# Expert weight stream of the MoE layer: two chunks per DMA from chunk 80 on, with a table-driven ring of places and interleaved gate/up rows

A Trainium2 kernel in raw Bass, reviewed for correctness before it was run.

## The reference

~~~python
import math
import jax, jax.numpy as jnp
from jax import lax
import numpy as np
D_MODEL = 1024
BATCH = 1
SEQ = 256
DEPTH = 2
HEAD_DIM = 64
MOBA_HEADS = 8
DSA_HEADS = 8
MOBA_BLOCK = 256
MOBA_TOPK = 3
MOBA_QCHUNK = 32
DSA_TOPK = 256
DSA_QBLOCK = 128
IDX_HEADS = 4
IDX_DIM = 64
REL_BUCKETS = 32
REL_MAX_DIST = 1024
MLA_HEADS = 16
MLA_Q_RANK = 384
MLA_KV_RANK = 256
MLA_NOPE = 64
MLA_ROPE = 32
MLA_V = 64
MLA_QK = MLA_NOPE + MLA_ROPE
MLA_QBLOCK = 128
ROPE_BASE = 10000.0
D_FF_DENSE = 2816
N_EXPERTS = 8
TOP_K = 2
D_FF_EXPERT = 3584
EPS = 1e-6
EVEN_IN_SIZES = [MOBA_HEADS * HEAD_DIM] * 3 + [DSA_HEADS * HEAD_DIM] * 3 + [IDX_HEADS * IDX_DIM, IDX_DIM, IDX_HEADS]
D_IN_EVEN = sum(EVEN_IN_SIZES)
ODD_IN_SIZES = [MLA_Q_RANK, MLA_KV_RANK, MLA_ROPE]
D_IN_ODD = sum(ODD_IN_SIZES)
kernel_name = "hybrid_moba_dsa_mla_moe"
def _split(a, sizes):
    return jnp.split(a, [int(s) for s in np.cumsum(sizes)[:-1]], axis=-1)
def rmsnorm(x, g):
    xf = x.astype(jnp.float32)
    y = xf * lax.rsqrt(jnp.mean(xf * xf, axis=-1, keepdims=True) + EPS)
    return (y * g.astype(jnp.float32)).astype(x.dtype)
def rel_bucket(dist):
    n = jnp.maximum(dist, 0)
    max_exact = REL_BUCKETS // 2
    nf = jnp.maximum(n, 1).astype(jnp.float32)
    large = max_exact + (jnp.log(nf / max_exact) / math.log(REL_MAX_DIST / max_exact)
                         * (REL_BUCKETS - max_exact)).astype(jnp.int32)
    large = jnp.minimum(large, REL_BUCKETS - 1)
    return jnp.where(n < max_exact, n, large)
def moba_attention(q, k, v, rel_bias_h):
    B, S, H, Dh = q.shape
    nb = -(-S // MOBA_BLOCK)
    S_pad = nb * MOBA_BLOCK
    pad = S_pad - S
    to_bhsd = lambda a: jnp.pad(a, ((0, 0), (0, pad), (0, 0), (0, 0))).transpose(0, 2, 1, 3)
    qh, kh, vh = to_bhsd(q), to_bhsd(k), to_bhsd(v)
    kb = kh.reshape(B, H, nb, MOBA_BLOCK, Dh)
    vb = vh.reshape(B, H, nb, MOBA_BLOCK, Dh)
    kmean = jnp.mean(kb.astype(jnp.float32), axis=3)
    n_sel = min(MOBA_TOPK, nb - 1)
    scale = Dh ** -0.5
    bias_t = rel_bias_h.T.astype(jnp.float32)
    head_ix = jnp.arange(H)[None, :, None, None, None]
    gather_blocks = jax.vmap(jax.vmap(lambda a, i: a[i]))
    def chunk(c):
        t0 = c * MOBA_QCHUNK
        tq = t0 + jnp.arange(MOBA_QCHUNK)
        qc = lax.dynamic_slice_in_dim(qh, t0, MOBA_QCHUNK, axis=2)
        blk = t0 // MOBA_BLOCK
        k_own = lax.dynamic_index_in_dim(kb, blk, axis=2, keepdims=False)
        v_own = lax.dynamic_index_in_dim(vb, blk, axis=2, keepdims=False)
        s_own = blk * MOBA_BLOCK + jnp.arange(MOBA_BLOCK)
        lo = jnp.einsum('bhqd,bhkd->bhqk', qc, k_own, preferred_element_type=jnp.float32) * scale
        lo = lo + rel_bias_h.astype(jnp.float32)[rel_bucket(tq[:, None] - s_own[None, :])].transpose(2, 0, 1)[None]
        lo = jnp.where(s_own[None, :] <= tq[:, None], lo, -jnp.inf)
        if n_sel > 0:
            gate = jnp.einsum('bhqd,bhnd->bhqn', qc.astype(jnp.float32), kmean)
            gate = jnp.where(jnp.arange(nb) < blk, gate, -jnp.inf)
            g_val, sel = lax.top_k(gate, n_sel)
            valid = jnp.isfinite(g_val)
            k_sel = gather_blocks(kb, sel)
            v_sel = gather_blocks(vb, sel)
            s_sel = sel[..., None] * MOBA_BLOCK + jnp.arange(MOBA_BLOCK)
            ls = jnp.einsum('bhqd,bhqnkd->bhqnk', qc, k_sel, preferred_element_type=jnp.float32) * scale
            ls = ls + bias_t[head_ix, rel_bucket(tq[None, None, :, None, None] - s_sel)]
            ls = jnp.where(valid[..., None], ls, -jnp.inf)
            ls = ls.reshape(B, H, MOBA_QCHUNK, n_sel * MOBA_BLOCK)
            p = jax.nn.softmax(jnp.concatenate([lo, ls], axis=-1), axis=-1).astype(v.dtype)
            p_own, p_sel = p[..., :MOBA_BLOCK], p[..., MOBA_BLOCK:].reshape(B, H, MOBA_QCHUNK, n_sel, MOBA_BLOCK)
            return (jnp.einsum('bhqk,bhkd->bhqd', p_own, v_own)
                    + jnp.einsum('bhqnk,bhqnkd->bhqd', p_sel, v_sel))
        p = jax.nn.softmax(lo, axis=-1).astype(v.dtype)
        return jnp.einsum('bhqk,bhkd->bhqd', p, v_own)
    out = lax.map(chunk, jnp.arange(S_pad // MOBA_QCHUNK))
    return out.transpose(1, 0, 3, 2, 4).reshape(B, S_pad, H, Dh)[:, :S]
def dsa_attention(q, k, v, iq, ik, iw, rel_bias_h):
    B, S, H, Dh = q.shape
    n_keep = min(DSA_TOPK, S // 4)
    pos = jnp.arange(S)
    scale = Dh ** -0.5
    idx_scale = (IDX_DIM ** -0.5) * (IDX_HEADS ** -0.5)
    ikf = ik.astype(jnp.float32)
    bias = rel_bias_h.astype(jnp.float32)
    gather_keys = jax.vmap(lambda a, i: a[i])
    def block(c):
        t0 = c * DSA_QBLOCK
        tq = t0 + jnp.arange(DSA_QBLOCK)
        qc = lax.dynamic_slice_in_dim(q, t0, DSA_QBLOCK, axis=1)
        iqc = lax.dynamic_slice_in_dim(iq, t0, DSA_QBLOCK, axis=1).astype(jnp.float32)
        iwc = lax.dynamic_slice_in_dim(iw, t0, DSA_QBLOCK, axis=1).astype(jnp.float32)
        rel = jax.nn.relu(jnp.einsum('bqhd,bsd->bqhs', iqc, ikf))
        score = jnp.einsum('bqh,bqhs->bqs', iwc, rel) * idx_scale
        score = jnp.where(pos[None, None, :] <= tq[None, :, None], score, -jnp.inf)
        s_val, s_idx = lax.top_k(score, n_keep)
        valid = jnp.isfinite(s_val)
        k_sel = gather_keys(k, s_idx)
        v_sel = gather_keys(v, s_idx)
        lg = jnp.einsum('bqhd,bqkhd->bhqk', qc, k_sel, preferred_element_type=jnp.float32) * scale
        lg = lg + bias[rel_bucket(tq[None, :, None] - s_idx)].transpose(0, 3, 1, 2)
        lg = jnp.where(valid[:, None], lg, -jnp.inf)
        p = jax.nn.softmax(lg, axis=-1).astype(v.dtype)
        return jnp.einsum('bhqk,bqkhd->bqhd', p, v_sel)
    out = lax.map(block, jnp.arange(S // DSA_QBLOCK))
    return out.transpose(1, 0, 2, 3, 4).reshape(B, S, H, Dh)
def rope(x, pos):
    half = x.shape[-1] // 2
    freqs = ROPE_BASE ** (-jnp.arange(half, dtype=jnp.float32) / half)
    ang = pos.astype(jnp.float32)[:, None] * freqs
    cos, sin = jnp.cos(ang)[:, None, :], jnp.sin(ang)[:, None, :]
    xf = x.astype(jnp.float32)
    x1, x2 = xf[..., :half], xf[..., half:]
    return jnp.concatenate([x1 * cos - x2 * sin, x1 * sin + x2 * cos], axis=-1).astype(x.dtype)
def causal_attention_blocks(q, k, v):
    B, S, H, D = q.shape
    scale = D ** -0.5
    pos = jnp.arange(S)
    def block(c):
        t0 = c * MLA_QBLOCK
        tq = t0 + jnp.arange(MLA_QBLOCK)
        qc = lax.dynamic_slice_in_dim(q, t0, MLA_QBLOCK, axis=1)
        lg = jnp.einsum('bqhd,bshd->bhqs', qc, k, preferred_element_type=jnp.float32) * scale
        lg = jnp.where(pos[None, :] <= tq[:, None], lg, -jnp.inf)
        p = jax.nn.softmax(lg, axis=-1).astype(v.dtype)
        return jnp.einsum('bhqs,bshd->bqhd', p, v)
    out = lax.map(block, jnp.arange(S // MLA_QBLOCK))
    return out.transpose(1, 0, 2, 3, 4).reshape(B, S, H, v.shape[-1])
def sparse_mixers(h, w_in, moba_q_norm, moba_k_norm, dsa_q_norm, dsa_k_norm, rel_bias, w_out):
    B, S, _ = h.shape
    mq, mk, mv, dq, dk, dv, iq, ik, iw = _split(h @ w_in, EVEN_IN_SIZES)
    heads = lambda a, n: a.reshape(B, S, n, HEAD_DIM)
    mq = rmsnorm(heads(mq, MOBA_HEADS), moba_q_norm)
    mk = rmsnorm(heads(mk, MOBA_HEADS), moba_k_norm)
    dq = rmsnorm(heads(dq, DSA_HEADS), dsa_q_norm)
    dk = rmsnorm(heads(dk, DSA_HEADS), dsa_k_norm)
    a = moba_attention(mq, mk, heads(mv, MOBA_HEADS), rel_bias[:, :MOBA_HEADS])
    b = dsa_attention(dq, dk, heads(dv, DSA_HEADS), iq.reshape(B, S, IDX_HEADS, IDX_DIM), ik, iw,
                      rel_bias[:, MOBA_HEADS:])
    o = jnp.concatenate([a.reshape(B, S, -1), b.reshape(B, S, -1)], axis=-1)
    return o @ w_out
def mla_mixer(h, w_in, q_a_norm, kv_a_norm, w_uq, w_ukv, q_norm, k_norm, w_out):
    B, S, _ = h.shape
    pos = jnp.arange(S)
    cq, ckv, k_pe = _split(h @ w_in, ODD_IN_SIZES)
    q = (rmsnorm(cq, q_a_norm) @ w_uq).reshape(B, S, MLA_HEADS, MLA_QK)
    kv = (rmsnorm(ckv, kv_a_norm) @ w_ukv).reshape(B, S, MLA_HEADS, MLA_NOPE + MLA_V)
    k_nope, v = kv[..., :MLA_NOPE], kv[..., MLA_NOPE:]
    k = jnp.concatenate([k_nope, jnp.broadcast_to(k_pe[:, :, None, :], (B, S, MLA_HEADS, MLA_ROPE))], axis=-1)
    q = rmsnorm(q, q_norm)
    k = rmsnorm(k, k_norm)
    q = jnp.concatenate([q[..., :MLA_NOPE], rope(q[..., MLA_NOPE:], pos)], axis=-1)
    k = jnp.concatenate([k[..., :MLA_NOPE], rope(k[..., MLA_NOPE:], pos)], axis=-1)
    o = causal_attention_blocks(q, k, v)
    return o.reshape(B, S, MLA_HEADS * MLA_V) @ w_out
def swiglu(h, w_gate, w_up, w_down):
    return (jax.nn.silu(h @ w_gate) * (h @ w_up)) @ w_down
def moe_swiglu(h, w_router, b_router, w_gate, w_up, w_down):
    B, S, D = h.shape
    ht = h.reshape(B * S, D)
    logits = (ht @ w_router).astype(jnp.float32) + b_router.astype(jnp.float32)
    top_val, top_idx = lax.top_k(logits, TOP_K)
    gates = jax.nn.softmax(top_val, axis=-1)
    combine = jnp.sum(jax.nn.one_hot(top_idx, N_EXPERTS, dtype=jnp.float32) * gates[..., None], axis=1)
    y = jnp.zeros_like(ht)
    for e in range(N_EXPERTS):
        y = y + combine[:, e:e + 1].astype(h.dtype) * swiglu(ht, w_gate[e], w_up[e], w_down[e])
    return y.reshape(B, S, D)
def setup_inputs(seed: int = 0) -> dict:
    key = jax.random.key(seed)
    ks = iter(jax.random.split(key, 40))
    f32 = jnp.float32
    def w(shape, fan_in):
        return jax.random.normal(next(ks), shape, f32) * (fan_in ** -0.5)
    def gain(shape):
        return 1.0 + 0.1 * jax.random.normal(next(ks), shape, f32)
    NE = (DEPTH + 1) // 2
    NO = DEPTH // 2
    return {
        "x": jax.random.normal(next(ks), (BATCH, SEQ, D_MODEL), f32),
        "rel_bias": 0.5 * jax.random.normal(next(ks), (REL_BUCKETS, MOBA_HEADS + DSA_HEADS), f32),
        "mix_norm_e": gain((NE, D_MODEL)),
        "w_in_e": w((NE, D_MODEL, D_IN_EVEN), D_MODEL),
        "moba_q_norm": gain((NE, HEAD_DIM)),
        "moba_k_norm": gain((NE, HEAD_DIM)),
        "dsa_q_norm": gain((NE, HEAD_DIM)),
        "dsa_k_norm": gain((NE, HEAD_DIM)),
        "w_out_e": w((NE, (MOBA_HEADS + DSA_HEADS) * HEAD_DIM, D_MODEL), (MOBA_HEADS + DSA_HEADS) * HEAD_DIM),
        "ffn_norm_e": gain((NE, D_MODEL)),
        "w_gate_e": w((NE, D_MODEL, D_FF_DENSE), D_MODEL),
        "w_up_e": w((NE, D_MODEL, D_FF_DENSE), D_MODEL),
        "w_down_e": w((NE, D_FF_DENSE, D_MODEL), D_FF_DENSE),
        "mix_norm_o": gain((NO, D_MODEL)),
        "w_in_o": w((NO, D_MODEL, D_IN_ODD), D_MODEL),
        "q_a_norm": gain((NO, MLA_Q_RANK)),
        "kv_a_norm": gain((NO, MLA_KV_RANK)),
        "w_uq": w((NO, MLA_Q_RANK, MLA_HEADS * MLA_QK), MLA_Q_RANK),
        "w_ukv": w((NO, MLA_KV_RANK, MLA_HEADS * (MLA_NOPE + MLA_V)), MLA_KV_RANK),
        "mla_q_norm": gain((NO, MLA_QK)),
        "mla_k_norm": gain((NO, MLA_QK)),
        "w_out_o": w((NO, MLA_HEADS * MLA_V, D_MODEL), MLA_HEADS * MLA_V),
        "ffn_norm_o": gain((NO, D_MODEL)),
        "w_router": w((NO, D_MODEL, N_EXPERTS), D_MODEL),
        "b_router": 0.01 * jax.random.normal(next(ks), (NO, N_EXPERTS), f32),
        "w_gate_o": w((NO, N_EXPERTS, D_MODEL, D_FF_EXPERT), D_MODEL),
        "w_up_o": w((NO, N_EXPERTS, D_MODEL, D_FF_EXPERT), D_MODEL),
        "w_down_o": w((NO, N_EXPERTS, D_FF_EXPERT, D_MODEL), D_FF_EXPERT),
    }
def reference(x, rel_bias, mix_norm_e, w_in_e, moba_q_norm, moba_k_norm, dsa_q_norm, dsa_k_norm,
              w_out_e, ffn_norm_e, w_gate_e, w_up_e, w_down_e, mix_norm_o, w_in_o, q_a_norm, kv_a_norm,
              w_uq, w_ukv, mla_q_norm, mla_k_norm, w_out_o, ffn_norm_o, w_router, b_router,
              w_gate_o, w_up_o, w_down_o):
    for layer in range(DEPTH):
        i = layer // 2
        if layer % 2 == 0:
            h = rmsnorm(x, mix_norm_e[i])
            x = x + sparse_mixers(h, w_in_e[i], moba_q_norm[i], moba_k_norm[i], dsa_q_norm[i],
                                  dsa_k_norm[i], rel_bias, w_out_e[i])
            h = rmsnorm(x, ffn_norm_e[i])
            x = x + swiglu(h, w_gate_e[i], w_up_e[i], w_down_e[i])
        else:
            h = rmsnorm(x, mix_norm_o[i])
            x = x + mla_mixer(h, w_in_o[i], q_a_norm[i], kv_a_norm[i], w_uq[i], w_ukv[i],
                              mla_q_norm[i], mla_k_norm[i], w_out_o[i])
            h = rmsnorm(x, ffn_norm_o[i])
            x = x + moe_swiglu(h, w_router[i], b_router[i], w_gate_o[i], w_up_o[i], w_down_o[i])
    return x
_drawn_inputs = setup_inputs
def setup_inputs(seed=0):
    import zlib
    import numpy as np
    out = dict(_drawn_inputs(seed))
    spreads = {}
    factors = {}
    for name, (base, spread) in spreads.items():
        noise = np.random.default_rng([zlib.crc32(name.encode()), seed]).standard_normal(out[name].shape)
        drawn = base * np.exp(spread * noise) if base else spread * noise
        out[name] = __import__('jax').numpy.asarray(drawn.astype(out[name].dtype))
    for name, factor in factors.items():
        out[name] = (out[name] * factor).astype(out[name].dtype)
    return out
~~~

## The kernel before

This version passed the check below.

Parts that the change does not touch are left out, as marked.

~~~python
import concourse.bass as bass
from concourse import mybir
from contextlib import ExitStack
P = 128
S = 256
TT = S // P
D = 1024
DC = D // P
HD = 64
NH = 16
IDXH = 4
BUCKETS = 32
FFD = 2816
QR, KVR, ROPE = 384, 256, 32
QKD = 96
NE = 8
FFE = 3584
DSA_KEEP = 64
EPS = 1e-6
MASKED = -1e30
TAKEN = -3e38
K_ID, K_IOTA, K_TRI, K_ONES = 0, 128, 256, 384
K_MASK = 512
K_COS, K_SIN = 896, 928
K_LOW = 960
K_ALL = 1024
LOG = 384
RAW = 7
STG = 6
LEAD = 3
CW = 2048
NT = 512
G_MIX_E, G_FFN_E, G_MIX_O, G_FFN_O, G_QA, G_KVA, G_HEAD, G_MLA, G_ROWS = 0, 8, 16, 24, 32, 35, 37, 41, 43
IDXW = IDXH * HD + HD + IDXH
FF_TILES = -(-FFD // NT)
FE_TILES = FFE // NT
HALF = P // 2
PAIRS = NE // 2
EW = FFE
PAIR_CHUNKS = 48
PHASES = ((False, "g"), (False, "u"), (True, "g"), (True, "u"), (False, "d"), (True, "d"))
SG, SU, DOWN, SMALL_DOWNS = 16, 24, 32, 40
E_PLACES = 11
Q = P // 4
QW = EW // 4
QB = QW // P
L_TILES, S_TILES = 3, 2
L_CAP, S_CAP = L_TILES * Q, S_TILES * Q
X_CAP = L_CAP + S_CAP
YC = D // 4
SPARES = NE + PAIRS
SPARE_DOWN = 4 * FE_TILES
SPARE_CHUNKS = SPARE_DOWN + FFE // P // 2
SPARE_PICK_AT = 16
GROUPS = 4
LG0 = 5
GH = NH // GROUPS
def hybrid_trunk(nc, x, rel_bias, mix_norm_e, w_in_e, moba_q_norm, moba_k_norm, dsa_q_norm,
                 dsa_k_norm, w_out_e, ffn_norm_e, w_gate_e, w_up_e, w_down_e, mix_norm_o, w_in_o,
                 q_a_norm, kv_a_norm, w_uq, w_ukv, mla_q_norm, mla_k_norm, w_out_o, ffn_norm_o,
                 w_router, b_router, w_gate_o, w_up_o, w_down_o, consts, buckets, out):
    f32, f32r, i32 = mybir.dt.float32, mybir.dt.float32r, mybir.dt.int32
    ALU, ACT, AX = mybir.AluOpType, mybir.ActivationFunctionType, mybir.AxisListType
    def rows(w, r0, k, c0, n):
        return w[0][r0:r0 + k * P, c0:c0 + n].rearrange("(k p) n -> p k n", p=P)
    chunks = []
    def plan(aps):
        first = len(chunks)
        chunks.extend(aps)
        return first
    IN_TILES = [(6 * NT, IDXW)] + [(n * NT, NT) for n in range(6)]
    IN_TURN = [0, 1, 2, None, 3, 4, None]
    C_IN = plan([rows(w_in_e, kh * 512, 4, c, n) for c, n in IN_TILES for kh in range(2)])
    C_OUTE = plan([rows(w_out_e, kh * 512, 4, n * NT, NT) for kh in range(2) for n in range(2)])
    FF_W = [min(NT, FFD - j * NT) for j in range(FF_TILES)]
    C_FF = plan([rows((w_gate_e, w_up_e)[u], kh * 512, 4, j * NT, FF_W[j]) for j in range(FF_TILES)
                 for u, kh in (((0, 0), (0, 1), (1, 0), (1, 1)) if j else ((0, 0), (1, 0), (0, 1), (1, 1)))])
    C_FD = plan([rows(w_down_e, q * 256, 2, 0, D) for q in range(FFD // 256)])
    LAT = [(0, QR), (QR, KVR + ROPE)]
    C_LAT = plan([rows(w_in_o, kh * 512, 4, c, n) for c, n in LAT for kh in range(2)])
    C_HEADS = plan([a for g in range(GROUPS) for a in
                    (rows(w_uq, 0, 3, g * GH * QKD, GH * QKD), rows(w_ukv, 0, 2, g * GH * P, GH * P))])
    C_OUTO = plan([rows(w_out_o, kh * 512, 4, n * NT, NT) for n in range(2) for kh in range(2)])
    C_ROUTE = plan([rows(w_router, 0, DC, 0, NE)])
    C_MOE = len(chunks)
    with ExitStack() as ctx:
        sems = {}
        def sem(name):
            if name not in sems:
                sems[name] = ctx.enter_context(nc.semaphore(name))
            return sems[name]
        def sb(name, shape, dt=f32):
            return ctx.enter_context(nc.sbuf_tensor(name, shape, dt))
# ... lines 94 to 96 left out
        a_lo = sb("a_lo", [P, DC, S], f32r)
        assert nc.sbuf_base == raw_at + 4 * 8 * EW
        places_raw = nc.alloc_sbuf_tensor_at("places_raw", [P, 8, EW], f32, offset=raw_at)
        X = sb("X", [P, TT, D])
        a_hi = sb("a_hi", [P, DC, S], f32r)
# ... lines 102 to 119 left out
        base = nc.sbuf_base - 4 * arena_words
        def place(at, name, shape, dt=f32):
            n = 1
            for v in shape[1:]:
                n *= v
            assert at + n <= arena_words, (name, at + n)
            return nc.alloc_sbuf_tensor_at(name, shape, dt, offset=base + 4 * at), at + n
        xn, z = place(0, "xn", [P, TT, D])
        v0, _ = place(0, "v0", [P, TT, NH * HD])
        qT0, z = place(z, "qT0", [P, 8, S])
# ... lines 130 to 168 left out
        EB = FFE // P - DC
# ... lines 170 to 183 left out
        back_s, z = place(z, "back_s", [P, S_TILES, S])
        places, z2 = place(z, "places", [P, 3, EW])
        xT, z1 = place(z + 2 * EW, "xT", [P, DC, S])
        ffg, _ = place(z1, "ffg", [P, D])
        junk, _ = place(z2, "junk", [P, TT, NT])
        xe = nc.alloc_sbuf_tensor_at("xe", [P, DC, X_CAP], f32, offset=a_hi_at)
        back_l = nc.alloc_sbuf_tensor_at("back_l", [P, L_TILES, S], f32, offset=a_hi_at + 4 * DC * X_CAP)
        xpick = cst[:, K_MASK:K_MASK + TT * X_CAP].rearrange("p (t s) -> p t s", t=TT)
        rt_last = nm[:, :, :].rearrange("p a b -> p (a b)")
        wr = cst[:, K_COS:K_COS + DC * NE].rearrange("p (k n) -> p k n", k=DC)
        PS = ctx.enter_context(nc.psum_tensor("PS", [P, 8, NT], f32))
        bias_dram = nc.dram_tensor("bias_scratch", [16, LOG], f32)
        raw_full = [sem(f"raw_full{i}") for i in range(RAW)]
        ex_full = [sem(f"ex_full{i}") for i in range(E_PLACES)]
        hi_done, lo_done, mm_done = sem("hi_done"), sem("lo_done"), sem("mm_done")
        FB0 = [sum(w // 256 for w in FF_W[:j]) for j in range(FF_TILES + 1)]
        def hi_slot(c):
            return RAW + (c + 3) % STG
        def is_split(c):
            return not C_HEADS <= c < C_OUTO
        def parts_done(c):
            return sum(is_split(d) for d in range(c + 1))
        H_MOE, L_MOE = parts_done(C_OUTO + 3), parts_done(C_ROUTE)
        freed = {}
        for c in range(C_MOE):
            freed[c % RAW] = c + 1
            if c != C_ROUTE:
                freed[hi_slot(c)] = c + 1
        RING = ([places_raw[:, i, :] for i in (0, 4)] + [places[:, i, :] for i in (0, 1)]
                + [places_raw[:, i, :] for i in (1, 5, 2, 6, 7, 3)] + [places[:, 2, :]])
        def spanned(i):
            return [s for s in range(RAW + STG) if s * CW < (i + 1) * EW and (s + 1) * CW > i * EW]
        FREED = {n: max(freed[s] for s in spanned(i)) for n, i in ((0, 0), (1, 4), (4, 1), (5, 5), (6, 2), (7, 6), (8, 7), (9, 3))}
        def place_of(n):
            return RING[n % E_PLACES]
        def landed(n):
            return ex_full[n % E_PLACES], 16 * (n // E_PLACES + 1)
        def before(n):
            m = n - E_PLACES
            return m + 1 if m % PAIR_CHUNKS >= DOWN and m % 2 == 0 else m
        LAST = PAIRS * PAIR_CHUNKS - 1
        LAST_AT = NT + D
        LARGE_GATE, LARGE_UP, LARGE_DOWN = (2, 4, 0), (6, 2, 4), (0, 1, 6)
        SMALL_GATE, SMALL_UP, SMALL_DOWN = (0, 6), (2, 4), (7, 5)
        FIRST_GATHER, GATHER, GATHER_S0 = (4, 5), (2, 3, 4), 6
        GATHERED = ((0, 3), (3, 6), (6, 8))
        PICKS = ((2, 0), (2, S), (3, 0), (4, 0), (4, S))
        BACK_L, BACK_S, LAST_BACK = (0, 1, 2, 3), (2, 3, 4, 5), (0, 1, 2, 3)
        def two_banks(b):
            return PS[:, b:b + 2, :].rearrange("p a n -> p (a n)")[:, 0:QW]
        def e_block(f, low=False):
            if f < EB:
                return (e_lo0 if low else e_hi0)[:, f, :]
            return (a_lo if low else a_hi)[:, f - EB, P:2 * P]
        def e_four(t_tile, b, low=False):
            f = 16 * t_tile + 4 * b
            if f < EB:
                return (e_lo0 if low else e_hi0)[:, f:f + 4, :]
            return (a_lo if low else a_hi)[:, f - EB:f - EB + 4, P:2 * P]
        def turned_blocks(e, T, j):
            f0, n = 16 * T, E_BLOCKS[T]
            return e[:, f0:f0 + 4 * n, j * Q:(j + 1) * Q].rearrange("p (g b) i -> p b g i", b=n)
        def turned_bank(bank, T):
            n = E_BLOCKS[T]
            return PS[:, bank, 0:n * P].rearrange("p (b g i) -> p b g i", b=n, i=Q)
        def spare_gate_bank(u):
            return 2 + u % 2 if u < FE_TILES - 1 else 4
        def spare_up_bank(u):
            return u % 2 if u < FE_TILES - 1 else 5
        def gates_at(u):
# ... lines 254 to 258 left out
        M_SPARE = C_MOE + PAIRS * PAIR_CHUNKS
        F_SPARE = [16 * len(range(i, C_MOE, RAW)) for i in range(RAW)]
        H_SPARE, L_SPARE = H_MOE, L_MOE
        SPARE_BACK = (6, 7, 4, 5)
        def logits_of(h):
            return lg[:, h % LG0, :] if h % LG0 < 4 else lg_last[:, :]
        TURN_AT, EVAC_AT, LAST_TURNS, LAST_EVACS = 1, 0, (4, 6), (5, 7)
        TURN_DVE = (0, 1, 2)
        FFG_AT = 8
        def turn_group_bank(h):
            return (2 if h >= GH * (GROUPS - 1) else 6) + h % 2
        def turn_bank(m, half):
            return (4, 6, 4, 0, 2)[m] + half
        N_GAINS = 5
        block = ctx.enter_context(nc.Block())
        @block.sync
        def _(sp):
            for c, src in enumerate(chunks):
                if c < 2:
                    cols = slice(c * NT, (c + 1) * NT)
                    sp.dma_start(X[:, :, cols], x[0].rearrange("(t p) d -> p t d", p=P)[:, :, cols])\
                        .then_inc(sem(f"x_in{c}"), 16)
                if c == 2:
                    sp.dma_start(cst[:, P:K_ALL], consts[:, P:K_ALL]).then_inc(sem("cst_in"), 16)
                    sp.dma_start(bias_in[:, 0:LOG], buckets).then_inc(sem("buckets_in"), 16)
                    sp.dma_start(bias_in[0:BUCKETS, LOG:LOG + 16], rel_bias).then_inc(sem("buckets_in"), 16)
                if c >= RAW:
                    sp.wait_ge(mm_done, c - RAW + 1)
                k, n = src.shape[1], src.shape[2]
                sp.dma_start(raw[:, c % RAW, 0:k * n].rearrange("p (k n) -> p k n", k=k), src)\
                    .then_inc(raw_full[c % RAW], 16)
            def expert_chunk(p, k, e):
                n = p * PAIR_CHUNKS + k
                at = k % 8
                if n >= E_PLACES:
                    sp.wait_ge(mm_done, C_MOE + before(n) + 1)
                if k >= DOWN:
                    rows_g = w_down_o[0][bass.ds(e, 1), at // 2 * QW:(at // 2 + 1) * QW, :]
                    src = rows_g.rearrange("a (p k) n -> p a (k n)", p=P)[:, :, at % 2 * EW:(at % 2 + 1) * EW]
                else:
                    src = (w_gate_o if PHASES[k // 8][1] == "g" else w_up_o)[0][bass.ds(e, 1), at * P:(at + 1) * P, :]\
                        .rearrange("a p n -> p a n")
                dst = place_of(n).rearrange("p (a n) -> p a n", a=1)
                if n == LAST:
                    sp.dma_start(dst[:, :, 0:LAST_AT], src[:, :, 0:LAST_AT]).then_inc(landed(n)[0], 16)
                    sp.dma_start(dst[:, :, LAST_AT:EW], src[:, :, LAST_AT:EW]).then_inc(sem("last_full"), 16)
                else:
                    sp.dma_start(dst, src).then_inc(landed(n)[0], 16)
            def order_of(p):
                return sp.value_load(order[0:1, bass.ds(p, 1)], min_val=0, max_val=NE - 1)
            def pair_weights(p, k0, large_e, small_e):
                for k in range(k0, PAIR_CHUNKS):
                    expert_chunk(p, k, small_e if PHASES[k // 8][0] else large_e)
            for n in range(E_PLACES - 1):
                if n == 2:
                    sp.wait_ge(sem("at_olo"), NH)
                if n in FREED:
                    sp.wait_ge(mm_done, FREED[n])
                expert_chunk(0, n, 0)
            sp.wait_ge(sem("hn_set"), 2)
            sp.wait_ge(mm_done, C_ROUTE + 1)
            for n in range(E_PLACES - 1, SG):
                expert_chunk(0, n, 0)
            sp.wait_ge(sem("order_set"), 1)
            pair_weights(0, SG, 0, order_of(PAIRS))
            for p in range(1, PAIRS):
                pair_weights(p, 0, order_of(p), order_of(p + PAIRS))
            def spare_chunk(i, k, e):
                slot = k % RAW
                sp.wait_ge(mm_done, M_SPARE + k - RAW + 1 + i * SPARE_CHUNKS)
                if k < SPARE_DOWN - 4:
                    w = (w_gate_o, w_up_o)[k // 4 % 2]
                    src = w[0][bass.ds(e, 1), (k % 4) * 256:(k % 4) * 256 + 256, (k // 8) * D:(k // 8 + 1) * D]
                elif k < SPARE_DOWN:
                    w = (w_gate_o, w_up_o)[k // 2 % 2]
                    src = w[0][bass.ds(e, 1), (k % 2) * 512:(k % 2) * 512 + 512, FFE - NT:FFE]
                else:
                    q = k - SPARE_DOWN
                    src = w_down_o[0][bass.ds(e, 1), q * 256:(q + 1) * 256, :]
                if k < SPARE_DOWN:
                    src = src.rearrange("a (k p) n -> p (a k) n", p=P)
                else:
                    src = src.rearrange("a (p k) n -> p (a k) n", p=P)
                sp.dma_start(raw[:, slot, :].rearrange("p (k n) -> p k n", k=src.shape[1]), src)\
                    .then_inc(raw_full[slot], 16)
            sp.wait_ge(sem("need_set"), 1)
            most = sp.value_load(need[0:1, SPARES:SPARES + 1], min_val=-S, max_val=S)
            with sp.If(most > 0):
                sp.wait_ge(sem("moe_add"), 8 * PAIRS)
                with sp.Fori(0, SPARES) as e:
                    tokens = sp.value_load(need[0:1, bass.ds(e, 1)], min_val=-S, max_val=S)
                    with sp.If(tokens > 0):
                        expert = sp.value_load(order[0:1, bass.ds(e, 1)], min_val=0, max_val=NE - 1)
                        for k in range(SPARE_CHUNKS):
                            spare_chunk(e, k, expert)
# ... lines 354 to 358 left out
            for g in range(4):
                cols = slice(g * YC, (g + 1) * YC)
                sp.wait_ge(sem("moe_add"), 8 * PAIRS - 3 + g)
                sp.dma_start(out[0].rearrange("(t p) d -> p t d", p=P)[:, :, cols], X[:, :, cols]).then_inc(sem("stored"), 16)
            sp.wait_ge(sem("stored"), 4 * 16)
        @block.scalar
        def _(act):
            nsplit = [0]
            def split(c):
                assert nsplit[0] == c
                nsplit[0] += 1
                if c == C_ROUTE or not is_split(c):
                    return
                act.wait_ge(raw_full[c % RAW], 16 * (c // RAW + 1))
# ... lines 373 to 386 left out
            def norm_squares(q, half):
# ... lines 388 to 391 left out
                cols = slice(half * NT, (half + 1) * NT)
                if q == 3 and half:
                    act.wait_ge(sem("norm_ss"), 4 * q + 2)
                for t in range(TT):
                    nc.scalar.activation(junk[:, t, :] if q == 3 else xn[:, t, cols], X[:, t, cols], ACT.Square,
                                         accum_out=nst[:, q, 2 * half + t:2 * half + t + 1]).then_inc(sem("norm_ss"), 1)
            def norm_root(q):
# ... lines 399 to 421 left out
            def heads(h0, n, logits, probs_t):
                for s in range(n + 4):
# ... lines 424 to 430 left out
                    if s < n:
# ... lines 432 to 435 left out
                        nc.scalar.activation(logits[:, h % 4, P:LOG], logits[:, h % 4, P:LOG], ACT.Exp,
                                             bias=nm[:, h, 1:2], accum_out=rs[:, h, 1:2]).then_inc(sem("at_exp"), 1)
                    if s >= 4 and (h0 + s - 4) % 2:
                        h = h0 + s - 4
                        act.wait_ge(sem("at_pv"), h + 1)
# ... lines 441 to 577 left out
            split_to(C_LAT + 4)
            def lat_evac(ds):
                for d in ds:
                    bank, off = ((4, 0), (4, S), (5, 0), (6, 0), (6, S))[d]
# ... lines 582 to 655 left out
            def large_silu(p, j):
                act.wait_ge(mm_done, C_MOE + p * PAIR_CHUNKS + 8)
                nc.scalar.activation(e_l[:, j, :], two_banks(LARGE_GATE[j]), ACT.Silu).then_inc(sem("l_silu"), 1)
            def large_turned(p, j):
                act.wait_ge(sem("l_tr"), 3 * p + j + 1)
                nc.scalar.activation(e_l[:, j, :], two_banks(LARGE_UP[j]), ACT.Copy).then_inc(sem("l_ev"), 1)
            def small_silu(p, j):
                act.wait_ge(mm_done, C_MOE + p * PAIR_CHUNKS + SU)
                nc.scalar.activation(e_s[:, j, :], two_banks(SMALL_GATE[j]), ACT.Silu).then_inc(sem("s_silu"), 1)
            def small_turned(p, j):
                act.wait_ge(sem("s_tr"), 2 * p + j + 1)
                nc.scalar.activation(e_s[:, j, :], two_banks(SMALL_UP[j]), ACT.Copy).then_inc(sem("s_ev"), 1)
            def large_result(p):
                act.wait_ge(mm_done, C_MOE + p * PAIR_CHUNKS + SMALL_DOWNS)
                for j in range(L_TILES):
                    nc.scalar.activation(y_l[:, j, :], PS[:, LARGE_DOWN[j], 0:YC], ACT.Copy).then_inc(sem("l_y"), 1)
            def small_result(p):
                act.wait_ge(mm_done, C_MOE + (p + 1) * PAIR_CHUNKS)
                nc.scalar.activation(y_s[:, 0, :], PS[:, SMALL_DOWN[0], 0:YC], ACT.Copy).then_inc(sem("s_y0"), 1)
            def pair(p, follow):
# ... lines 676 to 726 left out
            with act.If(most > 0):
                act.wait_ge(sem("moe_add"), 8 * PAIRS)
                with act.Fori(0, SPARES) as e:
                    tokens = act.value_load(need[0:1, bass.ds(e, 1)], min_val=-S, max_val=S)
# ... lines 731 to 740 left out
        def _(dve):
# ... lines 742 to 1079 left out
            TH = TT * GH
# ... lines 1081 to 1158 left out
            R = lambda k: rt[:, k, 0:TT * NE].rearrange("p (t e) -> p t e", t=TT)
            F = lambda k: rt[:, k, :].rearrange("p (t e f) -> p t e f", t=TT, e=NE)
# ... lines 1161 to 1177 left out
            FAR = 1000.0
# ... lines 1179 to 1184 left out
            def by_size():
# ... lines 1186 to 1205 left out
                nc.vector.tensor_copy(order[:, 0:NE], row(4)[0:1, :])
                nc.vector.tensor_copy(order[:, NE:SPARES], row(4)[0:1, 0:PAIRS]).then_inc(sem("order_set"), 1)
                over = rt[0:1, 8, 5 * NE:5 * NE + SPARES]
                nc.vector.tensor_scalar(over[:, 0:PAIRS], row(3)[0:1, 0:PAIRS], -float(L_CAP), None, ALU.add)
# ... lines 1210 to 1234 left out
            def gather_picks(p, large, small):
# ... lines 1236 to 1242 left out
                ins.then_inc(sem("moe_pick"), 1)
            def gated_picks(dst, e, c, n, done):
                slots = [P, P // n, n]
                for t in range(TT):
# ... lines 1247 to 1277 left out
            def large_mul(p, j):
                dve.wait_ge(sem("l_silu"), 3 * p + j + 1)
                dve.wait_ge(mm_done, C_MOE + p * PAIR_CHUNKS + SG)
                nc.vector.tensor_tensor(e_l[:, j, :], two_banks(LARGE_UP[j]), e_l[:, j, :], ALU.mult).then_inc(sem("l_mul"), 1)
            def small_mul(p, j):
                dve.wait_ge(sem("s_silu"), 2 * p + j + 1)
                dve.wait_ge(mm_done, C_MOE + p * PAIR_CHUNKS + DOWN)
                nc.vector.tensor_tensor(e_s[:, j, :], two_banks(SMALL_UP[j]), e_s[:, j, :], ALU.mult).then_inc(sem("s_mul"), 1)
            def small_result(p):
                dve.wait_ge(mm_done, C_MOE + (p + 1) * PAIR_CHUNKS)
                nc.vector.tensor_copy(y_s[:, 1, :], PS[:, SMALL_DOWN[1], 0:YC]).then_inc(sem("s_y1"), 1)
            def pair(p, follow):
# ... lines 1290 to 1378 left out
        def _(pool):
# ... lines 1380 to 1388 left out
            for m, src in enumerate((mla_q_norm, mla_k_norm)):
                pool.dma_start(grow[G_MLA + m:G_MLA + m + 1, :].rearrange("r (a n) -> r a n", a=2),
                               src[:, 0:64].unsqueeze(1).to_broadcast([1, 2, 64])).then_inc(sem("rows_in"), 16)
            for m, src in enumerate((moba_q_norm, moba_k_norm, dsa_q_norm, dsa_k_norm)):
                pool.dma_start(grow[G_HEAD + m:G_HEAD + m + 1, :].rearrange("r (a n) -> r a n", a=2),
                               src.unsqueeze(1).to_broadcast([1, 2, HD])).then_inc(sem("rows_in"), 16)
            pool.wait_ge(sem("brow_set"), 1)
            pool.dma_start(bias_dram[:, :], brow[:, :]).then_inc(sem("bias_out"), 16)
# ... lines 1397 to 1407 left out
        def _(pe):
            def high(dst, xh, xl, wh, first):
                nc.tensor.matmul(dst, xh, wh, start=first, stop=False)
                nc.tensor.matmul(dst, xl, wh, start=False, stop=False)
            def low(dst, xh, wl, last):
                return nc.tensor.matmul(dst, xh, wl, start=False, stop=last)
            def chunk(c, kn, n, body):
                pe.wait_ge(hi_done, parts_done(c))
                hi = w_r[:, hi_slot(c), 0:kn * n].rearrange("p (k n) -> p k n", k=kn)
                lo = w_r[:, c % RAW, 0:kn * n].rearrange("p (k n) -> p k n", k=kn)
                body(hi, lo, lambda: pe.wait_ge(lo_done, parts_done(c))).then_inc(mm_done, 1)
            def part(c, first, last, k0, kn, n, bank, xh=a_hi, xl=a_lo, norm=None, amid=None):
                def body(hi, lo, low_ready):
# ... lines 1421 to 1666 left out
            for q in range(FFD // 256):
                pe.wait_ge(sem("ff_lo"), q + 1)
                def body(hi, lo, low_ready):
                    for half in range(2):
# ... lines 1671 to 1678 left out
                        for t in range(TT):
                            for k in range(2):
                                f = 2 * q + k
                                ins = low(PS[:, 2 * half + t, :], act_hi[:, f, t * P:(t + 1) * P], lo[:, k, cols],
                                          f == FFD // P - 1)
                        if half == 0 and q == FFD // 256 - 1:
                            ins.then_inc(sem("down_half"), 1)
                    return ins
# ... lines 1687 to 1693 left out
            project(C_LAT + 2, 2, 4, LAT[1][1], 2)
            def turn_lat(ds):
                for d in ds:
                    bank, off = ((4, 0), (4, S), (5, 0), (6, 0), (6, S))[d]
                    for t in range(TT):
# ... lines 1699 to 1739 left out
            pe.wait_ge(sem("item_read"), 2 * (GROUPS - 1))
            pe.wait_ge(sem("v_read"), GROUPS - 1)
            heads(NH, NH, lambda h, t: qkT[0:QKD, h - NH, t * P:(t + 1) * P],
                  lambda h: qkT[0:QKD, h - NH, S:2 * S],
                  lambda h, t: v1[:, t, (h - NH) * 64:(h - NH + 1) * 64], pT1)
            pe.wait_ge(sem("at_olo"), NH)
            project(C_OUTO, 2, 4, NT, 0)
            part(C_OUTO + 2, True, False, 0, 4, NT, 2)
            norm_turn(3, 0)
            part(C_OUTO + 3, False, True, 4, 4, NT, 2)
            def route(half):
                pe.wait_ge(sem("xt_act"), half + 1)
                pe.wait_ge(sem("xt_dve"), half + 1)
                for dc in range(4 * half, 4 * half + 4):
                    for t in range(TT):
                        ins = nc.tensor.matmul(PS[:, t, 0:NE], xT[:, dc, t * P:(t + 1) * P], wr[:, dc, :],
                                               start=dc == 0, stop=dc == DC - 1)
                return ins
            pe.wait_ge(lo_done, L_MOE)
            route(0)
            norm_turn(3, 1)
            route(1).then_inc(mm_done, 1)
            pe.wait_ge(sem("sel_set"), 1)
            tri, ones = cst[:, K_TRI:K_TRI + P], cst[:, K_ONES:K_ONES + P]
            sel = [rt[:, 6, t * NE:(t + 1) * NE] for t in range(TT)]
            nc.tensor.matmul(PS[:, 4, 0:NE], tri, sel[0], start=True, stop=True)
            nc.tensor.matmul(PS[:, 4, NE:2 * NE], ones, sel[0], start=True, stop=False)
            nc.tensor.matmul(PS[:, 4, NE:2 * NE], tri, sel[1], start=False, stop=True).then_inc(sem("place_mm"), 1)
            nc.tensor.matmul(PS[:, 6, 0:TT * NE], ones, rt[:, 6, 0:TT * NE], start=True, stop=True).then_inc(sem("count_mm"), 1)
            pe.wait_ge(sem("hn_set"), 2)
            def spare_gather(i):
                pe.wait_ge(sem("spare_pick"), i + 1)
                for h in range(2):
                    for d in range(4):
                        dc = 4 * h + d
                        for t in range(TT):
                            ins = nc.tensor.matmul(PS[:, 4 + h, d * P:(d + 1) * P], xn[:, t, dc * P:(dc + 1) * P],
                                                   pick[:, t, :], start=t == 0, stop=t == 1)
                    ins.then_inc(sem("spare_gath"), 1)
            def gather_first():
                pe.wait_ge(sem("moe_pick"), 1)
                for h in range(2):
                    for d in range(4):
                        dc = 4 * h + d
                        for t in range(TT):
                            ins = nc.tensor.matmul(PS[:, FIRST_GATHER[h], d * L_CAP:(d + 1) * L_CAP], xn[:, t, dc * P:(dc + 1) * P],
                                                   xpick[:, t, 0:L_CAP], start=t == 0, stop=t == 1)
                    ins.then_inc(sem("moe_gath"), 1)
            def gather_small():
                pe.wait_ge(sem("moe_pick"), 2)
                for dc in range(DC):
                    for t in range(TT):
                        ins = nc.tensor.matmul(PS[:, GATHER_S0, dc * S_CAP:(dc + 1) * S_CAP], xn[:, t, dc * P:(dc + 1) * P],
                                               xpick[:, t, L_CAP:X_CAP], start=t == 0, stop=t == 1)
                ins.then_inc(sem("moe_gath"), 1)
            def gather(p):
                pe.wait_ge(sem("moe_pick"), p + 2)
                for i, (a, b) in enumerate(GATHERED):
                    for dc in range(a, b):
                        for t in range(TT):
                            ins = nc.tensor.matmul(PS[:, GATHER[i], (dc - a) * X_CAP:(dc - a + 1) * X_CAP],
                                                   xn[:, t, dc * P:(dc + 1) * P], xpick[:, t, :], start=t == 0, stop=t == 1)
                    ins.then_inc(sem("moe_gath"), 1)
            def turn_picks(p):
                pe.wait_ge(sem("moe_pickg"), p + 1)
                for j, (bank, off) in enumerate(PICKS):
                    for t in range(TT):
                        ins = nc.tensor.transpose(PS[:, bank, off + t * P:off + (t + 1) * P], gpick[:, t, j, :], ident)
                ins.then_inc(sem("moe_turn"), 1)
            def bring_back(of, y, tiles, banks):
                for t in range(TT):
                    for j in range(tiles):
                        for g in range(4):
                            rows_g = slice(g * Q, (g + 1) * Q)
                            ins = nc.tensor.matmul(PS[:, banks[g], t * YC:(t + 1) * YC], of[rows_g, j, t * P:(t + 1) * P],
                                                   y[rows_g, j, :], start=j == 0, stop=j == tiles - 1)
                            if t == TT - 1 and j == tiles - 1:
                                ins.then_inc(sem("moe_sc"), 1)
            def back_large(p):
                pe.wait_ge(sem("l_y"), L_TILES * (p + 1))
                bring_back(back_l, y_l, L_TILES, BACK_L)
            def back_small(p, banks):
                pe.wait_ge(sem("s_y0"), p + 1)
                pe.wait_ge(sem("s_y1"), p + 1)
                bring_back(back_s, y_s, S_TILES, banks)
            def two_rows(block, f):
                return block.rearrange("p (q r k) -> p q k r", r=P, k=2)[:, f // 2, f % 2, :]
            def tile_waits(p, k, j):
                if k == 0 and j == 0:
                    pe.wait_ge(sem("x_act"), 2 * p + 2 if p else 1)
                    if p:
                        pe.wait_ge(sem("x_dve"), p + 1)
                        pe.wait_ge(sem("moe_add"), 8 * p - 4)
                elif k == 0 and j == 1:
                    if p:
                        pe.wait_ge(sem("s_y1"), p)
                    else:
                        pe.wait_ge(sem("x_dve"), 1)
                elif k == 8 and j == 0:
                    if p:
                        pe.wait_ge(sem("s_y0"), p)
                    else:
                        pe.wait_ge(sem("x_act"), 2)
                elif k == 8:
                    pe.wait_ge(sem("l_silu"), 3 * p + j)
                elif k == SG and j == 0:
                    pe.wait_ge(sem("l_silu"), 3 * p + 3)
                elif k == SG:
                    pe.wait_ge(sem("l_ev"), 3 * p + 1)
                elif k == SU:
                    pe.wait_ge(sem("l_ev"), 3 * p + 2 + j)
                    pe.wait_ge(sem("moe_back"), 3 * p + 2 + j)
                elif k == DOWN and j == 0:
                    pe.wait_ge(sem("s_silu"), 2 * p + 2)
                elif k == SMALL_DOWNS and j == 0:
                    pe.wait_ge(sem("s_ev"), 2 * p + 2)
            def tile_products(p, k, j):
                small, kind = PHASES[k // 8]
                at = k % 8
                w = place_of(p * PAIR_CHUNKS + k)
                tile_waits(p, k, j)
                x0 = (L_CAP if small else 0) + j * Q
                bank = {"g": (LARGE_GATE, SMALL_GATE), "u": (LARGE_UP, SMALL_UP)}[kind][small][j]
                for c0, c in ((0, NT), (NT, QW - NT)):
                    for g in range(4):
                        ins = nc.tensor.matmul(PS[g * Q:(g + 1) * Q, bank + c0 // NT, 0:c], xe[:, at, x0:x0 + Q],
                                               w[:, g * QW + c0:g * QW + c0 + c], start=at == 0, stop=at == DC - 1)
                return ins
            def gate_up(p, k):
                pe.wait_ge(*landed(p * PAIR_CHUNKS + k))
                for j in range(S_TILES if PHASES[k // 8][0] else L_TILES):
                    ins = tile_products(p, k, j)
                ins.then_inc(mm_done, 1)
            def down_columns(n, kk, g):
                if kk < 3 or (kk == 3 and g < 2):
                    return place_of(n)[:, kk * D + g * YC:kk * D + (g + 1) * YC]
                return place_of(n + 1)[:, kk * D + g * YC - EW:kk * D + (g + 1) * YC - EW]
            def down(p, k):
                small, _ = PHASES[k // 8]
                G, half = k % 8 // 2, k % 2
                n = p * PAIR_CHUNKS + k
                pe.wait_ge(*landed(n))
                tile_waits(p, k, 0)
                acts = e_s if small else e_l
                for kk in range(3, QB) if half else range(3):
                    if n == LAST and kk == 5:
                        pe.wait_ge(sem("last_full"), 16)
                    for j in range(S_TILES if small else L_TILES):
                        bank = (SMALL_DOWN if small else LARGE_DOWN)[j]
                        for g in range(4):
                            ins = nc.tensor.matmul(PS[g * Q:(g + 1) * Q, bank, 0:YC],
                                                   acts[:, j, kk * P + G * Q:kk * P + (G + 1) * Q], down_columns(n - half, kk, g),
                                                   start=G == 0 and kk == 0, stop=G == 3 and kk == QB - 1)
                ins.then_inc(mm_done, 1)
            def turn(e, j, bank):
# ... lines 1895 to 1904 left out
            def pair(p, follow):
                n = p * PAIR_CHUNKS
                for k in range(SG):
                    gate_up(p, k)
                    if p == 0 and k == 2:
                        gather_small()
                pe.wait_ge(*landed(n + SG))
                tile_products(p, SG, 0)
                turn_large(p, 0)
                pe.wait_ge(*landed(n + SG + 1))
                tile_products(p, SG + 1, 0)
                for k in (SG, SG + 1):
# ... lines 1917 to 1930 left out
                gate_up(p, SG + 7)
                for k in range(SU, DOWN):
                    gate_up(p, k)
                for j in range(S_TILES):
# ... lines 1935 to 1952 left out
            def spare_body(k, w, low):
# ... lines 1954 to 1970 left out
                return ins
            def spare_products(dst, xh, xl, w, low, first, last):
                if low:
                    return nc.tensor.matmul(dst, xh, w, start=False, stop=last)
# ... lines 1975 to 2013 left out
            for p in range(PAIRS):
                pair(p, p < PAIRS - 1)
            pe.wait_ge(sem("moe_add"), 8 * PAIRS)
            most = pe.value_load(need[0:1, SPARES:SPARES + 1], min_val=-S, max_val=S)
            with pe.If(most > 0):
# ... lines 2019 to 2029 left out
_INS = ['x', 'rel_bias', 'mix_norm_e', 'w_in_e', 'moba_q_norm', 'moba_k_norm', 'dsa_q_norm', 'dsa_k_norm',
# ... lines 2031 to 2059 left out
def kernel(**inputs):
# ... lines 2061 to 2068 left out
    for name, value in given:
        a = _np.ascontiguousarray(value)
        arrays[f"in_{name}_dram"] = a
        args.append(nc.dram_tensor(f"in_{name}_dram", a.shape, _mybir.dt.from_np(a.dtype), kind="ExternalInput").ap())
    args.append(nc.dram_tensor("out_0_dram", (1, S, D), _mybir.dt.float32, kind="ExternalOutput").ap())
# ... lines 2074 to 2077 left out
~~~

## The change

From chunk `JOINED = 80` on, the expert weights are fetched two chunks per `dma_start`, into two ring places that are neighbours in SBUF, so each partition receives one run of `2 * EW` words and there are half as many transfers. A table built ahead of time (`ring_at`, `freed_by`, `full_at`) gives each chunk its place, the `mm_done` count that frees that place, and the semaphore value that marks arrival. To make a pair of gate or up chunks contiguous per partition, the weight rows are dealt out as `(p k)` with k = 2. The token gathers pick matching columns of `xn` through `x_rows`.

~~~diff
--- before.py
+++ after.py
@@ -40,8 +40,9 @@
 PAIR_CHUNKS = 48
 PHASES = ((False, "g"), (False, "u"), (True, "g"), (True, "u"), (False, "d"), (True, "d"))
 SG, SU, DOWN, SMALL_DOWNS = 16, 24, 32, 40
 E_PLACES = 11
+JOINED = 80
 Q = P // 4
 QW = EW // 4
 QB = QW // P
 L_TILES, S_TILES = 3, 2
@@ -213,15 +214,32 @@
                 + [places_raw[:, i, :] for i in (1, 5, 2, 6, 7, 3)] + [places[:, 2, :]])
         def spanned(i):
             return [s for s in range(RAW + STG) if s * CW < (i + 1) * EW and (s + 1) * CW > i * EW]
         FREED = {n: max(freed[s] for s in spanned(i)) for n, i in ((0, 0), (1, 4), (4, 1), (5, 5), (6, 2), (7, 6), (8, 7), (9, 3))}
+        BOTH = ([places_raw[:, i:i + 2, :].rearrange("p a n -> p (a n)") for i in (0, 2, 4, 6)]
+                + [places[:, 0:2, :].rearrange("p a n -> p (a n)")])
+        HALVES = ((0, 4), (7, 9), (1, 5), (6, 8), (2, 3))
+        BOTH_TURN = sorted(range(5), key=lambda i: max((JOINED - E_PLACES + (r - JOINED) % E_PLACES) for r in HALVES[i]))
+        ring_at, freed_by, held, filled = [], [], [None] * E_PLACES, [0] * E_PLACES
+        full_at = []
+        for n in range(PAIRS * PAIR_CHUNKS):
+            joined = n >= JOINED
+            both = HALVES[BOTH_TURN[(n - JOINED) // 2 % 5]] if joined else (n % E_PLACES,)
+            r = both[n % 2] if joined else both[0]
+            if not joined or n % 2 == 0:
+                old = [held[i] for i in both if held[i] is not None]
+                freed_by.append(max(m + 1 + ((m >= JOINED or m % PAIR_CHUNKS >= DOWN) and m % 2 == 0) for m in old) if old else None)
+                filled[both[0]] += 1
+            else:
+                freed_by.append(freed_by[-1])
+            full_at.append((both[0], 16 * filled[both[0]]))
+            ring_at.append(r)
+            held[r] = n
         def place_of(n):
-            return RING[n % E_PLACES]
+            return RING[ring_at[n]]
         def landed(n):
-            return ex_full[n % E_PLACES], 16 * (n // E_PLACES + 1)
-        def before(n):
-            m = n - E_PLACES
-            return m + 1 if m % PAIR_CHUNKS >= DOWN and m % 2 == 0 else m
+            i, v = full_at[n]
+            return ex_full[i], v
         LAST = PAIRS * PAIR_CHUNKS - 1
         LAST_AT = NT + D
         LARGE_GATE, LARGE_UP, LARGE_DOWN = (2, 4, 0), (6, 2, 4), (0, 1, 6)
         SMALL_GATE, SMALL_UP, SMALL_DOWN = (0, 6), (2, 4), (7, 5)
@@ -289,22 +307,28 @@
                     .then_inc(raw_full[c % RAW], 16)
             def expert_chunk(p, k, e):
                 n = p * PAIR_CHUNKS + k
                 at = k % 8
-                if n >= E_PLACES:
-                    sp.wait_ge(mm_done, C_MOE + before(n) + 1)
+                if n >= JOINED and n % 2:
+                    return
+                if freed_by[n] is not None:
+                    sp.wait_ge(mm_done, C_MOE + freed_by[n])
                 if k >= DOWN:
                     rows_g = w_down_o[0][bass.ds(e, 1), at // 2 * QW:(at // 2 + 1) * QW, :]
-                    src = rows_g.rearrange("a (p k) n -> p a (k n)", p=P)[:, :, at % 2 * EW:(at % 2 + 1) * EW]
+                    src = rows_g.rearrange("a (p k) n -> p a (k n)", p=P)
                 else:
-                    src = (w_gate_o if PHASES[k // 8][1] == "g" else w_up_o)[0][bass.ds(e, 1), at * P:(at + 1) * P, :]\
-                        .rearrange("a p n -> p a n")
-                dst = place_of(n).rearrange("p (a n) -> p a n", a=1)
-                if n == LAST:
-                    sp.dma_start(dst[:, :, 0:LAST_AT], src[:, :, 0:LAST_AT]).then_inc(landed(n)[0], 16)
-                    sp.dma_start(dst[:, :, LAST_AT:EW], src[:, :, LAST_AT:EW]).then_inc(sem("last_full"), 16)
+                    rows_g = (w_gate_o if PHASES[k // 8][1] == "g" else w_up_o)[0][bass.ds(e, 1), at // 2 * 2 * P:(at // 2 + 1) * 2 * P, :]
+                    src = rows_g.rearrange("a (p k) n -> p a (k n)", p=P)
+                if n >= JOINED:
+                    dst = BOTH[HALVES.index((ring_at[n], ring_at[n + 1]))].rearrange("p (a n) -> p a n", a=1)
+                    if n + 1 == LAST:
+                        sp.dma_start(dst[:, :, 0:EW + LAST_AT], src[:, :, 0:EW + LAST_AT]).then_inc(landed(n)[0], 16)
+                        sp.dma_start(dst[:, :, EW + LAST_AT:], src[:, :, EW + LAST_AT:]).then_inc(sem("last_full"), 16)
+                    else:
+                        sp.dma_start(dst, src).then_inc(landed(n)[0], 16)
                 else:
-                    sp.dma_start(dst, src).then_inc(landed(n)[0], 16)
+                    sp.dma_start(place_of(n).rearrange("p (a n) -> p a n", a=1), src[:, :, at % 2 * EW:(at % 2 + 1) * EW])\
+                        .then_inc(landed(n)[0], 16)
             def order_of(p):
                 return sp.value_load(order[0:1, bass.ds(p, 1)], min_val=0, max_val=NE - 1)
             def pair_weights(p, k0, large_e, small_e):
                 for k in range(k0, PAIR_CHUNKS):
@@ -1766,8 +1790,10 @@
             nc.tensor.matmul(PS[:, 4, NE:2 * NE], ones, sel[0], start=True, stop=False)
             nc.tensor.matmul(PS[:, 4, NE:2 * NE], tri, sel[1], start=False, stop=True).then_inc(sem("place_mm"), 1)
             nc.tensor.matmul(PS[:, 6, 0:TT * NE], ones, rt[:, 6, 0:TT * NE], start=True, stop=True).then_inc(sem("count_mm"), 1)
             pe.wait_ge(sem("hn_set"), 2)
+            def x_rows(t, dc):
+                return xn[:, t, dc // 2 * 2 * P:(dc // 2 + 1) * 2 * P].rearrange("p (r k) -> p k r", k=2)[:, dc % 2, :]
             def spare_gather(i):
                 pe.wait_ge(sem("spare_pick"), i + 1)
                 for h in range(2):
                     for d in range(4):
@@ -1781,25 +1807,25 @@
                 for h in range(2):
                     for d in range(4):
                         dc = 4 * h + d
                         for t in range(TT):
-                            ins = nc.tensor.matmul(PS[:, FIRST_GATHER[h], d * L_CAP:(d + 1) * L_CAP], xn[:, t, dc * P:(dc + 1) * P],
+                            ins = nc.tensor.matmul(PS[:, FIRST_GATHER[h], d * L_CAP:(d + 1) * L_CAP], x_rows(t, dc),
                                                    xpick[:, t, 0:L_CAP], start=t == 0, stop=t == 1)
                     ins.then_inc(sem("moe_gath"), 1)
             def gather_small():
                 pe.wait_ge(sem("moe_pick"), 2)
                 for dc in range(DC):
                     for t in range(TT):
-                        ins = nc.tensor.matmul(PS[:, GATHER_S0, dc * S_CAP:(dc + 1) * S_CAP], xn[:, t, dc * P:(dc + 1) * P],
+                        ins = nc.tensor.matmul(PS[:, GATHER_S0, dc * S_CAP:(dc + 1) * S_CAP], x_rows(t, dc),
                                                xpick[:, t, L_CAP:X_CAP], start=t == 0, stop=t == 1)
                 ins.then_inc(sem("moe_gath"), 1)
             def gather(p):
                 pe.wait_ge(sem("moe_pick"), p + 2)
                 for i, (a, b) in enumerate(GATHERED):
                     for dc in range(a, b):
                         for t in range(TT):
                             ins = nc.tensor.matmul(PS[:, GATHER[i], (dc - a) * X_CAP:(dc - a + 1) * X_CAP],
-                                                   xn[:, t, dc * P:(dc + 1) * P], xpick[:, t, :], start=t == 0, stop=t == 1)
+                                                   x_rows(t, dc), xpick[:, t, :], start=t == 0, stop=t == 1)
                     ins.then_inc(sem("moe_gath"), 1)
             def turn_picks(p):
                 pe.wait_ge(sem("moe_pickg"), p + 1)
                 for j, (bank, off) in enumerate(PICKS):
~~~

## The check

The check is the build for the chip, then a run in the instruction-level simulator with its race detector on. The run must end, and the outputs must be finite and agree with the reference within bounds. The ways it can end:

A. it passes
B. a data race: two accesses to the same memory (SBUF, PSUM or DRAM) that nothing orders, a PSUM bank conflict among them
C. a semaphore race: a wait that different increments can meet, or an increment or clear that is not ordered with a wait and can change what the wait sees
D. deadlock or hang: instructions wait on each other for ever, whether the build finds the cycle, the simulator stops, or the run times out
E. NaN or inf turns up in an output or on the way
F. wrong values: finite, but they differ from the reference by more than the check allows
G. a read of memory that was never written or still holds another tile's data, or an access out of bounds
H. the build refuses the kernel: no space, an operand or instruction that the hardware rules do not allow, or a check of the builder such as low-precision accumulation
I. the chip stops the program with an error

## The review, before the run

**Row layout.** Gate/up chunk `at` now holds, on partition p, row `at//2*256 + 2p + at%2`. `x_rows(t, dc)` selects column `dc//2*256 + 2r + dc%2`. The contraction order agrees for all eight chunks. All three expert gathers use `x_rows`. `spare_gather` keeps the old order, and `spare_chunk` keeps its own layout. Safe.

**Down layout.** A group has QW = 896 rows, so `(p k)` gives k = 7 and a run of 7168 = 2·EW words. Its halves equal the old slices. Safe.

**Before chunk 80.** `held[r]` is n−11, and `freed_by` reproduces `before(n)+1`. For n < 11 it is None, and the explicit `FREED` waits remain. `filled` reproduces `n // E_PLACES + 1`. Safe.

**Last chunk.** The transfer is split at `EW + LAST_AT`. Tap kk = 5 starts at 5·1024 − 3584 = 1536 = `LAST_AT` and waits for `last_full`. Safe.

**Semaphore counts.** Each joined pair adds 16 to `ex_full[both[0]]`, and both of its chunks wait for that value. A refill is issued only after `mm_done` shows the previous wait on that semaphore has passed. No count is ambiguous.

**Deadlock.** Chunks 80, 82, 84, 86, 88 and 90 wait for 75, 76, 78, 79, 80 and 82 finished chunks. Each of those counts needs only earlier loads. Safe.

**Places: the spot that deserves least trust.** `HALVES` must list the ring indices of the two rows each `BOTH` view covers. `RING` puts places_raw rows 0, 4 at indices 0, 1 and places rows 0, 1 at 2, 3. Rows `(1, 5, 2, 6, 7, 3)` follow at 4 to 9, and places row 2 is at 10. So:
- `BOTH[0]`, raw rows 0–1: ring (0, 4). Matches.
- `BOTH[1]`, raw rows 2–3: ring (6, 9). The table says `(7, 9)`.
- `BOTH[2]`, raw rows 4–5: ring (1, 5). Matches.
- `BOTH[3]`, raw rows 6–7: ring (7, 8). The table says `(6, 8)`.
- `BOTH[4]`, places rows 0–1: ring (2, 3). Matches.

Indices 6 and 7 are exchanged. The `FREED` table confirms this: it pairs n = 6 with row 2 and n = 7 with row 6.

**Trace.** At chunk 80, rings 0..10 last hold 77, 78, 79, 69, 70, 71, 72, 73, 74, 75, 76. `BOTH_TURN` sorts to [3, 1, 0, 2, 4].
- Chunks 80/81 take `HALVES[3]` = (6, 8). The DMA fills raw rows 6 and 7. `place_of(80)` is `RING[6]`, raw row 2, which still holds chunk 72.
- Chunks 82/83 take `HALVES[1]` = (7, 9). SP waits only for `C_MOE + 76`, then writes raw rows 2 and 3.

Chunk 80 is k = 32 of pair 1. `down` reads `place_of(80)` for kk 0–2, and chunk 81 reads it again for kk = 3, g < 2. Before these matmuls PE has waited on `ex_full[6]`, not on `ex_full[7]`, which marks the 82/83 transfer. SP issues that transfer before chunk 80 is consumed. PE's read of raw row 2 and the DMA's write to it therefore have no order between them. As the Trainium skill's DMA page states, transfers are ordered for a kernel only through their completion semaphores, so the earlier landing of 80/81 proves nothing about 82/83.

The fault repeats. Load 90/91 waits for 82 finished chunks and writes raw row 6, which chunk 82 reads through `RING[7]`.

With lucky timing the run would still multiply by the wrong weights, either chunk 72's up weights or chunk 82's. The race detector should object first. The stale bytes are finite and the views are in bounds, so NaN and out-of-bounds are unlikely.

Chances: A 3%, B 86%, C 1%, D 1%, E 1%, F 6%, G 1%, H 1%, I 0%.
Forecast: B

## The result

The version failed with a data race.

~~~text
RaceCondition: Single-core race (core 0)
READ(places_raw_50) without proper synchronization with prior op WRITE(places_raw_50) that updates ex_full7 to 128, but this READ only waited on ex_full7 >= 112. The prior op is SDMA packets on HWDGE queue of SP (qSPDynamicHW) engines 0,1,2,3,4,5,6,7,8,9,10,11,12,13,14,15 (#156 on engine 0).
Prior Instruction I-536 :  SP DMACopy wait:S[mm_done]>=146 out=[dt.float32@places_raw_50_set+7168:[[28672, 128], [1, 7168]], R64[SP_bcreg0_lo:SP_bcreg0_hi]] in=[dt.float32@in_w_down_o_dram_set:R[SP_tmp_420][[7168, 128], [1, 7168]], R64[SP_bcreg0_lo:SP_bcreg0_hi]] queue=qSPDynamicHW mode=Copy oob_is_err=True cce_op=AluOpType.bypass single_packet=False ant_dge_precooked=True  update:S[ex_full7]+=16
Current Instruction I-8432 :  PE Matmult wait:S[s_silu]>=4 out=[dt.float32@PS_set:[[4096, 32], [1, 256]]] in=[dt.float32@places_raw_50_set+7168:[[28672, 128], [1, 256]], dt.float32@e_l_95_set:[[2688, 128], [1, 32]]] start_tensor_calc=True stop_tensor_calc=False tile_size=(128, 32) tile_position=(0, 0) 
~~~

## The repair

A later version passed the same check. Against the failing version:

~~~diff
--- before.py
+++ after.py
@@ -211,19 +211,19 @@
             if c != C_ROUTE:
                 freed[hi_slot(c)] = c + 1
         RING = ([places_raw[:, i, :] for i in (0, 4)] + [places[:, i, :] for i in (0, 1)]
                 + [places_raw[:, i, :] for i in (1, 5, 2, 6, 7, 3)] + [places[:, 2, :]])
         def spanned(i):
             return [s for s in range(RAW + STG) if s * CW < (i + 1) * EW and (s + 1) * CW > i * EW]
         FREED = {n: max(freed[s] for s in spanned(i)) for n, i in ((0, 0), (1, 4), (4, 1), (5, 5), (6, 2), (7, 6), (8, 7), (9, 3))}
         BOTH = ([places_raw[:, i:i + 2, :].rearrange("p a n -> p (a n)") for i in (0, 2, 4, 6)]
                 + [places[:, 0:2, :].rearrange("p a n -> p (a n)")])
-        HALVES = ((0, 4), (7, 9), (1, 5), (6, 8), (2, 3))
+        HALVES = ((0, 4), (6, 9), (1, 5), (7, 8), (2, 3))
         BOTH_TURN = sorted(range(5), key=lambda i: max((JOINED - E_PLACES + (r - JOINED) % E_PLACES) for r in HALVES[i]))
         ring_at, freed_by, held, filled = [], [], [None] * E_PLACES, [0] * E_PLACES
         full_at = []
         for n in range(PAIRS * PAIR_CHUNKS):
             joined = n >= JOINED
             both = HALVES[BOTH_TURN[(n - JOINED) // 2 % 5]] if joined else (n % E_PLACES,)
             r = both[n % 2] if joined else both[0]
             if not joined or n % 2 == 0:
                 old = [held[i] for i in both if held[i] is not None]
~~~

## Why

**The fault.** Two tables describe the same memory and disagree. `BOTH` lists the five double views by SBUF row: raw rows 0–1, 2–3, 4–5, 6–7 and places rows 0–1. `HALVES` lists the ring indices of the two halves of each view.

In `RING`, the rows `(1, 5, 2, 6, 7, 3)` of `places_raw` stand at indices 4 to 9, so row 2 is index 6 and row 6 is index 7. The entry for rows 2–3 should therefore be (6, 9), and the entry for rows 6–7 should be (7, 8). The line `HALVES = ((0, 4), (7, 9), (1, 5), (6, 8), (2, 3))` has indices 6 and 7 exchanged. From chunk 80 on, SP writes through `BOTH`, while PE reads through `place_of`, which is `RING[ring_at[n]]`. The even chunk of each of these two pairs is read from a row where it was not put.

**How the message comes about.** The sort gives `BOTH_TURN` = [3, 1, 0, 2, 4].
- Chunks 80/81 get (6, 8). The DMA fills raw rows 6–7, and arrival is marked on `ex_full[6]`.
- Chunks 82/83 get (7, 9). The DMA fills raw rows 2–3, and arrival is marked on `ex_full[7]`.

`C_MOE` is 14 + 4 + 24 + 11 + 4 + 8 + 4 + 1 = 70, and `freed_by[82]` is 76. SP therefore waits for 146, which is the wait in I-536. Its destination, `+7168` with a run of 7168, is rows 2–3 of `places_raw`.

Ring 7 was filled by chunks 7, 18, 29, 40, 51, 62 and 73. PE's last wait there is 7 × 16 = 112, and the 82/83 load raises the semaphore to 128. Those are the two numbers in the message.

The reader waits for `s_silu` >= 4. That is `2 * p + 2` in `tile_waits` at `k == DOWN`, with p = 1, so it is chunk 48 + 32 = 80. It reads 256 words at `+7168`, the start of row 2, because `place_of(80)` is `RING[6]`. PE has waited on `ex_full[6]` for chunk 80, and that says nothing about the 82/83 load. SP may issue that load once 76 chunks are done, so nothing orders the write against the read.

**The repair.** The only changed line is `HALVES`, now with (6, 9) and (7, 8). Chunk 80 then waits on `ex_full[7]` >= 128 and reads `RING[7]`, row 6, which its own DMA filled. Chunk 82 uses row 2 and `ex_full[6]`.

`BOTH_TURN` and the `mm_done` thresholds come out the same (75 for the load of 80/81, 76 for 82/83). So the cure is not a stronger wait: reader and writer now name the same row. The second collision goes too. The 90/91 load waits for 82 finished chunks and writes row 6, which chunk 82 no longer reads.

Making PE wait for `ex_full[7]` >= 128 before chunk 80 would at most silence this one report: row 2 would then hold chunk 82's weights, and the 90/91 collision would remain (not run).

The `(p k)` row layout, `x_rows`, `freed_by` and the split last load are untouched by the repair, and the repaired version passes with them.

**Not settled.** The run stopped at the first race, so the size of the error in the output and the second collision were not observed.

## On a chip

Yes: chunk 80's down products would take raw row 2, which never holds chunk 80's weights, so the values would be wrong with either order of the load and the read, and the timing would decide which wrong weights are used. This rests on the code; the Trainium skill's DMA page adds that only a completion semaphore tells a kernel that a transfer has landed. No chip run is shown.

## The review in hindsight

The forecast was right, and so was the place. The deciding step was writing out which ring index holds each row of every `BOTH` view, comparing that with `HALVES`, and confirming it against the `FREED` pairs. The trace then named the exact reader, writer and semaphore that the tool reported: chunk 80 on raw row 2, the 82/83 load, and `ex_full[7]`.

One sentence claims too much: "SP issues that transfer before chunk 80 is consumed." The wait for `C_MOE + 76` only permits SP to issue the load by then; no line forces it to happen before chunk 80 is read. The race needs no more than that missing order, so the verdict is unaffected.

## What to carry to other kernels

When writer and reader reach one buffer through separate hand-written tables, resolve both to addresses for every entry, above all where the ring order is not the memory order. Better still, derive one table from the other or assert at build time that each joined view covers the two places it claims. Free counts and arrival counts can all be right while the place is wrong. A race reported against a semaphore the reader has no reason to wait on may mean that the reader looks in the wrong buffer, in which case an added wait would not cure it.
